# A change to a kernel

A Trainium2 kernel in Tile. Each change is traced through the code before it is run; then its result is given, and at the end why.

## The inputs

From the reference program:

~~~python
D_MODEL = 1024
BATCH = 1
SEQ = 128
DEPTH = 2
DEC_BATCH = 1
DEC_SEQ = 512
PAST_LEN = 128
GRID_W = 64
HEAD_DIM = 64
N_MOD = 6
EPS = 1e-6
ROPE_BASE = 10000.0
NEG = -1e30
MLA_HEADS = 12
Q_LORA = 384
KV_LORA = 256
QK_NOPE = 64
QK_ROPE = 32
V_DIM = 64
MLA_SCALE = (QK_NOPE + QK_ROPE) ** -0.5
MLA_QBLOCK = 128
POOL_WINDOWS = (2, 4, 8, 16)
POOL_GROUP = D_MODEL // 16
POOL_DIM = 4 * POOL_GROUP
NA_HEADS = 8
NA_KH_MAX = 8
NA_KW = 16
NA_QCB = 16
NA_KCB = 32
SWA_HEADS = 8
SWA_KV_HEADS = 2
SWA_GROUP = SWA_HEADS // SWA_KV_HEADS
SWA_WINDOW = 128
SWA_BLOCK = 128
D_FF = 2816
CONV_W = 3
EVEN_IN = Q_LORA + KV_LORA + QK_ROPE + POOL_DIM
ODD_IN = 3 * NA_HEADS * HEAD_DIM + (SWA_HEADS + 2 * SWA_KV_HEADS) * HEAD_DIM
MIX_WIDTH = MLA_HEADS * V_DIM + POOL_DIM
N_EVEN = (DEPTH + 1) // 2
N_ODD = DEPTH // 2
kernel_name = 'hybrid_diffusion_trunk_step'
~~~

The reference program's inputs, by name, type and shape:

~~~text
x_prompt: float32 [1, 128, 1024]
x_sample: float32 [1, 512, 1024]
cache_mla_latent: float32 [1, 1, 128, 288]
cache_na_kv: float32 [1, 1, 128, 2, 8, 64]
cache_swa_kv: float32 [1, 1, 128, 2, 2, 64]
c: float32 [1, 1024]
c_ctx: float32 [1024]
w_mod: float32 [2, 1024, 6144]
b_mod: float32 [2, 6144]
norm_mix: float32 [2, 1024]
norm_ffn: float32 [2, 1024]
norm_final: float32 [1024]
w_in_even: float32 [1, 1024, 928]
mla_q_norm: float32 [1, 384]
mla_kv_norm: float32 [1, 256]
w_uq: float32 [1, 384, 1152]
w_ukv: float32 [1, 256, 1536]
w_pool: float32 [1, 4, 64, 64]
pool_scale: float32 [1, 256]
w_out_even: float32 [1, 1024, 1024]
w_in_odd: float32 [1, 1024, 2304]
na_rpb: float32 [1, 8, 15, 31]
swa_sink: float32 [1, 8]
w_out_odd: float32 [1, 1024, 1024]
w_up: float32 [2, 1024, 5632]
conv_w: float32 [2, 3, 5632]
conv_b: float32 [2, 5632]
w_down: float32 [2, 2816, 1024]
~~~

## The kernel

This version passes the check below. Parts that the changes do not touch are left out, as marked.

~~~python
from collections import deque
from contextlib import ExitStack
import numpy as np
import concourse.bass as bass
from concourse import mybir
F32 = mybir.dt.float32
F32R = mybir.dt.float32r
AF = mybir.ActivationFunctionType
ALU = mybir.AluOpType
AX = mybir.AxisListType
PSUM = bass.MemoryType.PSUM
DRAM = bass.MemoryType.DRAM
P = 128
D = 1024
KT = 8
NS = 512
NP = 128
W = 642
PO = 513
EPS = 1e-6
DFF = 2816
NFF = 22
CHUNKS = ((0, 8), (8, 16), (16, 22))
MH = 12
NEG = -1e30
def Fv(ap):
    return ap.bitcast(F32)
HALF = ((0, 322), (322, 642))
PE = mybir.EngineType.PE
ENGINES = {PE, mybir.EngineType.Activation, mybir.EngineType.DVE, mybir.EngineType.Pool}
class Trunk:
    def __init__(self, tc, i, o):
        self.tc, self.nc, self.i, self.o = tc, tc.nc, i, o
        self.uid = 0
        self.jobs = deque()
        self.done = set()
        self.ready = deque()
        self.since = 0
    def T(self, pool, tag, shape, dt=F32, bufs=1):
        self.uid += 1
        return pool.tile(shape, dt, tag=tag, name=f"{tag}_{self.uid}", bufs=bufs)
    def pool(self, name, **kw):
        return self.tc.tile_pool(name=name, bufs=1, reuse_waits="tile", **kw)
    def PS(self, tag):
        banks, n = self.ptags[tag]
        return self.T(self.pt, tag, [P, 512 * banks], F32, n)
    def split(self, hi, lo, src, lo_engine=None):
        self.nc.scalar.copy(hi, src)
        (lo_engine or self.nc.vector).tensor_sub(lo, src, Fv(hi))
    def load_w(self, src, n, lo_engine=None):
        raw = self.T(self.wp, "raw", [P, n], F32, 3)
        self.nc.sync.dma_start(raw, src)
        hi = self.T(self.wp, "whi", [P, n], F32R, 3)
        lo = self.T(self.wp, "wlo", [P, n], F32R, 3)
        self.split(hi, lo, raw, lo_engine)
        return hi, lo
    def mm3(self, out, terms):
        for _ in self.mm3_steps(out, terms):
            pass
    def mm3_steps(self, out, terms):
        n, k = len(terms) * 3, 0
        for ah, al, bh, bl in terms:
            for l, r in ((ah, bh), (ah, bl), (al, bh)):
                self.pe = self.nc.tensor.matmul(out, lhsT=l, rhs=r, start=k == 0, stop=k == n - 1)
                k += 1
            yield 3 * max(out.shape[1], 256) / 2400
    def proj_steps(self, ps, w, rhs, half, stride=P, off=0, m=P, order=None):
        hi, lo = w
        c0, c1 = HALF[half]
        out = ps[:m, 512 - 322 + c0 : 512 - 322 + c1]
        terms = []
        for k in order or range(len(rhs[half])):
            rh, rl = rhs[half][k]
            a = slice(k * stride + off, k * stride + off + m)
            terms.append((hi[:, a], lo[:, a], rh, rl))
        yield from self.mm3_steps(out, terms)
    def proj_half(self, *a, **kw):
        for _ in self.proj_steps(*a, **kw):
            pass
    def proj(self, w, rhs, **kw):
        ps = self.PS("mm")
        for half in range(2):
            self.proj_half(ps, w, rhs, half, **kw)
        return ps[: kw.get("m", P), 190:832]
    def acts(self):
        return [[None] * KT, [None] * KT]
    def act(self, half):
        w = HALF[half][1] - HALF[half][0]
        return tuple(self.T(self.hp, "h" + "ab"[half], [P, w], F32R, 16) for _ in range(2))
    def add_job(self, key, gen):
        self.jobs.append((key, gen))
    def step(self):
        key, gen = self.jobs[0]
        try:
            return next(gen)
        except StopIteration:
            self.jobs.popleft()
            self.done.add(key)
            return 0.0
    def fill(self, us):
        while us > 0 and self.jobs:
            us -= self.step()
    def need(self, key):
        while key not in self.done:
            self.step()
    def after(self, a, b):
        self.tc.add_manual_dep(a.ins, b.ins.name, mybir.DependencyInfo(mybir.DependencyClass.NoSync, mybir.DependencyReason.DATA),
                               reason="issue order")
    def start(self, pool, h):
# ... lines 110 to 117 left out
        def products(m, k):
            raw = self.T(pool, "mraw", [P, D], F32, 8)
            nc.sync.dma_start(raw, i["w_mod"][0, k * P : (k + 1) * P, m * D : (m + 1) * D])
            for b in range(2):
                c = slice(b * 512, (b + 1) * 512)
                nc.tensor.matmul(rows[m][:2, c], lhsT=self.cs[:, k, :], rhs=raw[:, c], start=k == 0, stop=k == KT - 1)
        def take(m):
            row = self.T(pool, "mrow", [2, D], F32, 2)
            nc.scalar.copy(row[:, 0:512], rows[m][:2, 0:512])
            nc.scalar.copy(row[:, 512:D], rows[m][:2, 512:D])
            return row
        def column(m, row):
            col = self.PS("b")
            for k in range(KT):
                nc.tensor.matmul(col[:, 2 * k : 2 * k + 2], lhsT=row[:, k * P : (k + 1) * P], rhs=self.eye2, start=True, stop=True)
            self.mod_bias(0, m, slice(0, KT), col[:, 0:16].rearrange("p (k v) -> p k v", v=2))
        acc = [None, None]
        for k in range(KT):
            products(1, k)
            nc.sync.dma_start(x[k], i["xT"][:, k, :])
            for half in range(2):
                acc[half] = self.add_sq(pool, f"sq{half}", x[k][:, slice(*HALF[half])], acc[half])
        row = take(1)
        products(0, 0)
        rs = [None, None]
        for half, (a, b) in enumerate(HALF):
            rs[half] = self.rs(pool, acc[half], D, b - a)
            products(0, 1 + half)
            if not half:
                column(1, row)
        ts = [list(self.norm_scale(pool, x, rs[half], half, 0, 1, 16)) for half in range(2)]
        for k in range(3, KT):
            if k > 4:
                self.first_w.append(self.load_w(i["w_in_even"][(5, 6, 0)[k - 5]], D, nc.gpsimd))
            products(0, k)
        column(0, take(0))
        for half in range(2):
            self.norm_shift(h, ts[half], half, 0, 0)
    def mod_bias(self, l, m, ks, col):
        nc = self.nc
        n = ks.stop - ks.start
        b = self.bmod[:, l, m, ks].unsqueeze(2).to_broadcast([P, n, 2])
        dst = self.mod[l][:, m, ks]
        nc.vector.tensor_tensor(out=dst, in0=col, in1=b, op=ALU.add)
        if m in (1, 4):
            g = self.gains[:, 2 * l + (m == 4), ks].unsqueeze(2).to_broadcast([P, n, 2])
            nc.vector.scalar_tensor_tensor(out=dst, in0=dst, scalar=1.0, in1=g, op0=ALU.add, op1=ALU.mult)
    def mod_step(self, pool, l, m, u, k):
        nc = self.nc
        raw = self.T(pool, "mraw", [P, 512], F32, self.mraw)
        c0 = m * D + u * 512
        nc.sync.dma_start(raw, self.i["w_mod"][l, k * P : (k + 1) * P, c0 : c0 + 512])
        if k == 0:
            self.acc = [self.T(pool, f"acc{v}", [P, 512]) for v in range(2)]
        for v in range(2):
            acc, s = self.acc[v], self.cs[:, k, v : v + 1]
            if k == 0:
                nc.scalar.activation(acc, raw, AF.Copy, scale=s)
            elif v and not self.dve_mods:
                t = self.T(pool, "mt", [P, 512], F32, 2)
                nc.scalar.activation(t, raw, AF.Copy, scale=s)
                nc.gpsimd.tensor_add(acc, acc, t)
            else:
                nc.vector.scalar_tensor_tensor(out=acc, in0=raw, scalar=s, in1=acc, op0=ALU.mult, op1=ALU.add)
        if k < KT - 1:
            return
        red = self.T(self.cp, "mred", [P, 2, 16], F32, 3)
        for v in range(2):
            tr = self.T(pool, "mt", [P, 512], F32, 2)
            nc.vector.transpose(tr, self.acc[v])
            nc.vector.tensor_reduce(out=red[:, v, :], in_=tr.rearrange("p (c i) -> p c i", i=32), op=ALU.add, axis=AX.X)
        self.ready.append((l, m, u, red))
    def mod_finish(self, ps_tag):
        while self.ready:
            l, m, u, red = self.ready.popleft()
            col = self.PS(ps_tag)
            for q in range(4):
                mm = self.nc.tensor.matmul(col[:, 0:8], lhsT=self.sel[:, q, :], rhs=red[:, :, q::4], start=q == 0, stop=q == 3)
                self.after(mm, self.pe)
            self.mod_bias(l, m, slice(4 * u, 4 * u + 4), col[:, 0:8].rearrange("p (v k) -> p k v", v=2))
    def mods(self, pool, ps_tag, n):
        for _ in range(n):
            if self.todo:
                self.mod_step(pool, *self.todo.popleft())
            self.since = 0 if not self.ready else self.since + 1
            if self.since > 4:
                self.mod_finish(ps_tag)
    def rs(self, pool, acc, d, n, ps_tag="b"):
        nc = self.nc
        v = self.PS(ps_tag)[:, 0:n]
        nc.tensor.matmul(v, lhsT=self.ones, rhs=acc, start=True, stop=True)
        r = self.T(pool, "r", [P, 322], F32, 2)[:, :n]
        q = self.T(pool, "r2", [P, 322], F32, 1)[:, :n]
        pre = nc.scalar.preload_act_table_set("natural_log_exp_and_others")
        self.after(pre, self.squared)
        ln = nc.scalar.activation(r, v, AF.Ln, scale=1.0 / d, bias=self.eps)
        self.after(ln, pre)
        nc.scalar.activation(r, r, AF.Exp, scale=-0.5)
        nc.vector.tensor_mul(q, r, r)
        nc.vector.scalar_tensor_tensor(out=q, in0=v, scalar=EPS * d, in1=q, op0=ALU.add, op1=ALU.mult)
        nc.vector.tensor_scalar(out=q, in0=q, scalar1=-0.5 / d, scalar2=1.5, op0=ALU.mult, op1=ALU.add)
        nc.vector.tensor_mul(r, r, q)
        return r
    def add_sq(self, pool, tag, src, acc, engine=None):
        sq = self.T(pool, tag, [P, 322], F32, 2 if tag == "sqz" else 3)[:, : src.shape[1]]
        self.squared = self.nc.scalar.activation(sq, src, AF.Square)
        if acc is not None:
            (engine or self.nc.vector).tensor_add(sq, acc, sq)
        return sq
    def norm_half(self, pool, h, x, acc, half, l, ms, ma, bufs=2):
        rs = self.rs(pool, acc, D, HALF[half][1] - HALF[half][0])
        self.norm_shift(h, self.norm_scale(pool, x, rs, half, l, ma, bufs), half, l, ms)
    def parts(self, half):
        c0, c1 = HALF[half]
        for v, a, b in ((0, c0, min(c1, NS)), (1, max(c0, PO), min(c1, PO + NP))):
            if b > a:
                yield v, slice(a - c0, b - c0)
    def norm_scale(self, pool, x, rs, half, l, ma, bufs):
        c0, c1 = HALF[half]
        for k in range(KT):
            t = self.T(pool, "nt", [P, 322], F32, bufs)
            for v, c in self.parts(half):
                self.nc.vector.scalar_tensor_tensor(out=t[:, c], in0=x[k][:, c0:c1][:, c], scalar=self.mod[l][:, ma, k, v : v + 1],
                                                    in1=rs[:, c], op0=ALU.mult, op1=ALU.mult)
            yield t
    def norm_shift(self, h, ts, half, l, ms):
        nc = self.nc
        for k, t in enumerate(ts):
            hi, lo = self.act(half)
            if half:
                nc.gpsimd.memset(Fv(hi)[:, 190:320:129], 0.0)
                nc.gpsimd.memset(Fv(lo)[:, 190:320:129], 0.0)
            for v, c in self.parts(half):
                ss = self.mod[l][:, ms, k, v : v + 1]
                nc.scalar.activation(hi[:, c], t[:, c], AF.Identity, bias=ss)
                nc.vector.scalar_tensor_tensor(out=lo[:, c], in0=t[:, c], scalar=ss, in1=Fv(hi[:, c]), op0=ALU.add, op1=ALU.subtract)
            h[half][k] = (hi, lo)
    def add_x(self, l, m, j, xt, ps, a0, a1):
        nc = self.nc
        for v, a, b in ((0, a0, min(a1, NS)), (1, max(a0, PO), min(a1, PO + NP))):
            if b > a:
                nc.vector.scalar_tensor_tensor(out=xt[:, a:b], in0=ps[:, a:b], scalar=self.mod[l][:, m, j, v : v + 1],
                                               in1=xt[:, a:b], op0=ALU.mult, op1=ALU.add)
    def out_proj(self, pool, l, oT, xsrc, after):
        nc = self.nc
        x, w, h = [], [], self.acts()
        with self.pool(f"wout{l}") as wpool:
            for half in range(2):
                acc = None
                for j in range(KT):
                    if not half:
                        xt = self.T(pool, "x", [P, W], F32, 8)
                        nc.sync.dma_start(xt, xsrc[:, j, :])
                        x.append(xt)
                        raw = self.T(self.wp, "raw", [P, D], F32, 3)
                        nc.sync.dma_start(raw, self.i["w_out"][l, j])
                        if j < 3:
                            w.append([self.T(self.wp, t, [P, D], F32R, 3) for t in ("whi", "wlo")])
                        else:
                            w.append([self.T(wpool, "wo", [P, D], F32R, 10) for _ in range(2)])
                        self.split(*w[j], raw)
                    ps = self.PS("mm")
                    self.proj_half(ps, w[j], oT, half, order=(6, 7, 0, 1, 2, 3, 4, 5) if l == 0 else range(KT))
                    self.add_x(l, 2, j, x[j], ps[:, 190:832], *HALF[half])
                    acc = self.add_sq(pool, f"sq{half}", x[j][:, slice(*HALF[half])], acc)
                    after()
                self.mod_finish("b")
                self.norm_half(pool, h, x, acc, half, l, 3, 4)
        return x, h
    def lead(self, jobs, rhs, n):
        n = min(n, len(jobs))
        first = []
        for load, _ in jobs[:n]:
            ps, w = self.PS("mm"), load()
            self.proj_half(ps, w, rhs, 0)
            first.append((ps, w))
        for j, (load, evac) in enumerate(jobs):
            if j < n:
                ps, w = first[j]
                self.proj_half(ps, w, rhs, 1)
                evac(ps[:, 190:832])
            else:
                evac(self.proj(load(), rhs))
    def ffn(self, pool, l, h, x, after, tail):
        with self.pool(f"ffn_in{l}") as pi:
            self.ffn_body(pool, pi, l, h, x, after, tail)
    def ffn_body(self, pool, pi, l, h, x, after, tail):
        nc = self.nc
        cw, cb = self.convw[:, l], self.convb[:, l]
        g, half_done = {}, {}
        def evac(f, side, ps):
            j = side * NFF + f
            u = self.T(pi, "u", [P, W], F32, 4)
            nc.scalar.activation(u, ps, AF.Identity, scale=cw[:, j, 1:2], bias=cb[:, j : j + 1])
            nc.vector.scalar_tensor_tensor(out=u[:, 1:W], in0=ps[:, 0 : W - 1], scalar=cw[:, j, 0:1], in1=u[:, 1:W],
                                           op0=ALU.mult, op1=ALU.add)
            nc.vector.scalar_tensor_tensor(out=u[:, 0 : W - 1], in0=ps[:, 1:W], scalar=cw[:, j, 2:3], in1=u[:, 0 : W - 1],
                                           op0=ALU.mult, op1=ALU.add)
            if side == 0:
                half_done[f] = u
                return
            a = half_done.pop(f)
            nc.scalar.activation(u, u, AF.Silu)
            nc.vector.tensor_mul(a, a, u)
            hi = self.T(pi, "g", [P, W], F32R, 18)
            lo = self.T(pi, "g", [P, W], F32R, 18)
            self.split(hi, lo, a)
            g[f] = (hi, lo)
            after()
        def up(f, side):
            return (lambda: self.load_w(self.i["w_up"][l, f, side], D), lambda ps: evac(f, side, ps))
        for f0, f1 in CHUNKS:
            jobs = [up(f, side) for f in range(f0, f1) for side in range(2)]
            self.lead(jobs, h, 3 if f0 == 0 else 0)
            rhs = [[tuple(t[:, slice(*HALF[half])] for t in g[f]) for f in range(f0, f1)] for half in range(2)]
            load = lambda j: self.load_w(self.i["w_down"][l, j, :, f0 * P : f1 * P], (f1 - f0) * P)
            if f1 < NFF:
                for j in range(KT):
                    ps = self.proj(load(j), rhs)
                    self.add_x(l, 5, j, x[j], ps, 0, W)
                continue
            for half in range(2):
                acc = None
                for j in range(KT):
                    ps = self.PS("mm")
                    self.proj_half(ps, load(j), rhs, half)
                    self.add_x(l, 5, j, x[j], ps[:, 190:832], *HALF[half])
                    acc = self.add_sq(pool, f"sq{half}", x[j][:, slice(*HALF[half])], acc)
                tail(half, acc)
    def mla_in(self, pool, h):
        nc, i, o = self.nc, self.i, self.o
        with self.pool("mla_in") as pa:
            z = {}
            def keep(key):
                def evac(ps):
                    t = self.T(pa, "z", [P, W], F32, 6)
                    self.last = nc.scalar.copy(t, ps)
                    z[key] = t
                    if key in ("q2", "c1"):
                        ks = [z[key[0] + str(k)] for k in range(int(key[1]) + 1)]
                        r = self.T(pa, "rs", [P, W], F32, 2)
                        for a, b in HALF:
                            acc = None
                            for t in ks:
                                acc = self.add_sq(pa, "sqz", t[:, a:b], acc)
                            nc.vector.tensor_copy(r[:, a:b], self.rs(pa, acc, P * len(ks), b - a))
                        {"q2": queries, "c1": latents}[key](ks, r)
                return evac
            def queries(ks, rs):
                for k, t in enumerate(ks):
                    nc.vector.scalar_tensor_tensor(out=t, in0=t, scalar=self.gq[:, k : k + 1], in1=rs, op0=ALU.mult, op1=ALU.mult)
                    self.split(*self.qan[k], t)
            def latents(ks, rs):
                for k, t in enumerate(ks):
                    l32 = self.T(pa, "lat32", [P, 768], F32, 2)
                    nc.sync.dma_start(l32[:, 512:640], i["lat_ctx"][:, k, :])
                    for c, d in ((slice(0, NS), slice(0, NS)), (slice(PO, PO + NP), slice(640, 768))):
                        nc.vector.scalar_tensor_tensor(out=l32[:, d], in0=t[:, c], scalar=self.gkv[:, k : k + 1], in1=rs[:, c],
                                                       op0=ALU.mult, op1=ALU.mult)
                    nc.sync.dma_start(o["lat"][:, k, :], l32[:, 640:768])
                    self.split(*self.lat[k], l32)
            def rotary(ps):
                ktab = self.T(self.wp, "raw", [32, 2, NS], F32, 3)
                nc.sync.dma_start(ktab, i["ktab"])
                kr32 = self.T(self.wp, "raw", [32, 768], F32, 3)
                nc.sync.dma_start(kr32[:, 512:640], i["kr_ctx"])
                t = self.T(pa, "rs", [P, W], F32, 2)
                nc.vector.tensor_mul(kr32[:, 0:NS], ps[0:32, 0:NS], ktab[:, 0, :])
                nc.vector.tensor_mul(t[0:32, 0:NS], ps[32:64, 0:NS], ktab[:, 1, :])
                nc.vector.tensor_add(kr32[:, 0:NS], kr32[:, 0:NS], t[0:32, 0:NS])
                nc.scalar.copy(kr32[:, 640:768], ps[0:32, PO : PO + NP])
                nc.sync.dma_start(o["kr"], kr32[:, 640:768])
                krh, krl = (self.T(self.wp, t, [32, 768], F32R, 3) for t in ("whi", "wlo"))
                self.split(krh, krl, kr32)
                for kh, kl in self.K:
                    for r in (64, 96):
                        nc.sync.dma_start(Fv(kh[r : r + 32, :]), Fv(krh))
                        nc.sync.dma_start(Fv(kl[r : r + 32, :]), Fv(krl))
            wi = lambda j: lambda: self.first_w.pop(0) if j in (5, 6, 0) else self.load_w(i["w_in_even"][j], D)
            pooled = self.pool_window(pa)
            jobs = [(wi(5), lambda ps: pooled(0, ps)), (wi(6), lambda ps: pooled(1, ps))]
            jobs += [(wi(j), keep(key)) for j, key in ((0, "c0"), (1, "c1"), (2, "q0"), (3, "q1"), (4, "q2"))]
            def with_mods(jobs):
                return [(load, lambda ps, e=evac: (e(ps), self.mods(pa, "b", 3))) for load, evac in jobs]
            self.lead(with_mods(jobs[:4]), h, 3)
            rotary(self.proj(self.load_w(i["w_kr"], 512), h, stride=64, m=64))
            self.mods(pa, "b", 3)
            self.lead(with_mods(jobs[4:]), h, 0)
            for k, m in enumerate(self.pm):
                hi, lo = (self.T(self.mp, "q", [P, W], F32R, 6) for _ in range(2))
                self.after(nc.scalar.copy(hi, m), self.last)
                nc.vector.tensor_sub(lo, m, Fv(hi))
                self.pw.append((hi, lo))
    def pool_window(self, pa):
        nc, i = self.nc, self.i
        L = 8 + NS + 8 + NP + 8
        inv = self.T(pa, "inv", [P, 2, W])
        nc.sync.dma_start(inv, i["invcnt"])
        def f(k, z):
            x = self.T(pa, "px", [P, L])
            nc.gpsimd.memset(x, 0.0)
            xs, xp = x[:, 8 : 8 + NS], x[:, 528 : 528 + NP]
            nc.scalar.copy(xs, z[:, 0:NS])
            nc.scalar.copy(xp, z[:, PO : PO + NP])
            s = self.T(pa, "ps1", [P, L])
            s2 = self.T(pa, "ps2", [P, L])
            nc.gpsimd.tensor_add(s[:, 0 : L - 1], x[:, 0 : L - 1], x[:, 1:L])
            if k == 0:
                nc.scalar.copy(s2[0:64, 0 : L - 3], s[0:64, 0 : L - 3])
                nc.gpsimd.tensor_add(s2[64:P, 0 : L - 3], s[64:P, 0 : L - 3], s[64:P, 2 : L - 1])
            else:
                nc.gpsimd.tensor_add(s2[:, 0 : L - 3], s[:, 0 : L - 3], s[:, 2 : L - 1])
                nc.gpsimd.tensor_add(s[:, 0 : L - 7], s2[:, 0 : L - 7], s2[:, 4 : L - 3])
                nc.scalar.copy(s2[0:64, 0 : L - 7], s[0:64, 0 : L - 7])
                nc.gpsimd.tensor_add(s2[64:P, 0 : L - 15], s[64:P, 0 : L - 15], s[64:P, 8 : L - 7])
            m = self.T(pa, "z", [P, W], F32, 6)
            nc.gpsimd.memset(m[:, 512:642:129], 0.0)
            for c, b, n, xx in ((slice(0, NS), 8, NS, xs), (slice(PO, PO + NP), 528, NP, xp)):
                for r, w in ((slice(0, 64), (2, 8)[k]), (slice(64, P), (4, 16)[k])):
                    nc.gpsimd.tensor_tensor(out=m[r, c], in0=s2[r, b - w // 2 : b - w // 2 + n], in1=inv[r, k, c], op=ALU.mult)
                nc.gpsimd.tensor_sub(m[:, c], m[:, c], xx)
            self.pm.append(m)
        return f
    def pool_mix(self, k, oT, tag):
        wb, (hi, lo) = self.wpool, self.pw[k]
        for half, (a, b) in enumerate(HALF):
            ps = self.PS(tag)[:, 0 : b - a]
            c = slice(k * P, (k + 1) * P)
            self.mm3(ps, [(wb[0][:, c], wb[1][:, c], hi[:, a:b], lo[:, a:b])])
            y = self.T(self.mp, "q32", [P, 322], F32, 2)[:, 0 : b - a]
            self.nc.scalar.activation(y, ps, AF.Copy, scale=self.pscale[:, k : k + 1])
            oT[half][6 + k] = self.act(half)
            self.split(*oT[half][6 + k], y)
            yield 0.4
    def put_act(self, oT, k, src, lo_engine=None):
        for half, (a, b) in enumerate(HALF):
            oT[half][k] = self.act(half)
            self.split(*oT[half][k], src[:, a:b], lo_engine)
    def fetch(self, src, n, pool=None, tags=("whi", "wlo"), bufs=3):
        raw = self.T(self.wp, "raw", [P, n], F32, 3)
        self.nc.sync.dma_start(raw, src)
        def parts():
            hi, lo = (self.T(pool or self.wp, t, [P, n], F32R, bufs) for t in tags)
            self.split(hi, lo, raw, self.nc.gpsimd)
            return hi, lo
        return parts
    def mla_k(self, pair, part):
        hi, lo = self.wk
        c0, c1 = ((0, 512), (512, 768))[part]
        ps = self.PS("tr")
        self.mm3(ps[:, 0 : c1 - c0], [(hi[:, k * P : (k + 1) * P], lo[:, k * P : (k + 1) * P],
                                       self.lat[k][0][:, c0:c1], self.lat[k][1][:, c0:c1]) for k in range(2)])
        for j in range(2):
            kh, kl = self.K[(2 * pair + j) % 3]
            self.split(kh[0:64, c0:c1], kl[0:64, c0:c1], ps[64 * j : 64 * j + 64, 0 : c1 - c0])
    def mla_q(self, hd, half):
        nc = self.nc
        if half == 0:
            self.Q[hd] = tuple(self.T(self.mp, "q", [P, W], F32R, 6) for _ in range(2))
        (a, b), (wh, wl), q = HALF[half], self.wq[hd // 2], self.Q[hd]
        ps = self.PS("tr")[:, 0 : b - a]
        off = (hd % 2) * P
        self.mm3(ps, [(wh[:, k * 256 + off : k * 256 + off + P], wl[:, k * 256 + off : k * 256 + off + P],
                       self.qan[k][0][:, a:b], self.qan[k][1][:, a:b]) for k in range(3)])
        t = self.T(self.mp, "q32", [P, 322], F32, 2)[:, 0 : b - a]
        nc.vector.tensor_mul(t, ps, self.qtab[:, a:b])
        return lambda: self.split(q[0][:, a:b], q[1][:, a:b], t, nc.gpsimd)
    def mla_v(self, pool, g, tt):
        wh, wl = self.wv
        a = slice(tt * P, (tt + 1) * P)
        ps = self.PS("tr")[:, 0:256]
        self.mm3(ps, [(self.lat[k][0][:, a], self.lat[k][1][:, a], wh[:, k * 256 : (k + 1) * 256], wl[:, k * 256 : (k + 1) * 256])
                      for k in range(2)])
        v = self.T(pool, "v", [P, 4, 2, 64], F32R, 12)
        self.split(v[:, :, 0, :], v[:, :, 1, :], ps.rearrange("p (h d) -> p h d", d=64))
        self.V[g, tt] = v
    def mla_fetch(self, pool):
        i = self.i
        wk = self.fetch(i["w_uk"][0], 256, pool, ("wkh", "wkl"), 2)
        wp = self.fetch(i["w_pool"], 256, pool, ("wkh", "wkl"), 2)
        wv = self.fetch(i["w_uv"][0], 512)
        self.wk, self.wpool, self.wv = wk(), wp(), wv()
        self.wq = {pair: self.fetch(i["w_uq"][pair], 768)() for pair in range(2)}
    def mla(self, pool, oT):
        nc, i = self.nc, self.i
        class Unit:
            pass
        def scores(u, j):
            (qh, ql), (kh, kl) = self.Q[u.hd], self.K[u.hd % 3]
            a = slice((2 * u.hf + j) * P, (2 * u.hf + j + 1) * P)
            ps = u.ps = self.PS("sc")
            for c0 in (0, 320):
                self.mm3(ps[:, 192 + c0 : 512 + c0], [(qh[:, a], ql[:, a], kh[:, c0 : c0 + 320], kl[:, c0 : c0 + 320])])
            if u.hf and j:
                a = slice(PO, PO + NP)
                self.mm3(ps[:, 832:960], [(qh[:, a], ql[:, a], kh[:, 640:768], kl[:, 640:768])])
            nc.vector.tensor_reduce(out=u.nm[:, j : j + 1], in_=ps[:, 192:832], op=ALU.max, axis=AX.X, negate=True)
            if u.hf and j:
                nc.vector.tensor_reduce(out=u.nm[:, 2:3], in_=ps[:, 832:960], op=ALU.max, axis=AX.X, negate=True)
        def exps(u, j):
            p_ = self.T(pool, "p", [P, 640], F32, 4)
            nc.scalar.activation(p_, u.ps[:, 192:832], AF.Exp, bias=u.nm[:, j : j + 1], accum_out=u.s[:, j : j + 1])
            u.p.append(p_)
            if u.hf and j:
                p_ = self.T(pool, "pp", [P, P], F32, 2)
                nc.scalar.activation(p_, u.ps[:, 832:960], AF.Exp, bias=u.nm[:, 2:3], accum_out=u.s[:, 2:3])
                u.p.append(p_)
        def normed(u, j):
            for j in (1, 2) if u.hf and j else (j,):
                nc.vector.reciprocal(u.s[:, j : j + 1], u.s[:, j : j + 1])
                p_ = u.p[j]
                nc.gpsimd.tensor_tensor(out=p_, in0=p_, in1=u.s[:, j : j + 1].to_broadcast(list(p_.shape)), op=ALU.mult)
        def turn(u, c):
            src = [u.p[j][:, kt * P : (kt + 1) * P] for kt in range(2 * c, min(2 * c + 2, 5)) for j in range(2)]
            if c == 2 and u.hf:
                src.append(u.p[2])
            tp = self.PS("tr")
            for j, p_ in enumerate(src):
                nc.tensor.transpose(tp[:, j * P : (j + 1) * P], p_, self.ident)
            n = len(src) * P
            u.t[c] = tuple(self.T(pool, "pt", [P, 512], F32R, 6) for _ in range(2))
            nc.scalar.copy(u.t[c][0][:, 0:n], tp[:, 0:n])
            return lambda: nc.vector.tensor_sub(u.t[c][1][:, 0:n], tp[:, 0:n], Fv(u.t[c][0][:, 0:n]))
        def weigh(u, c):
            if c == 0:
                u.o = self.PS("o")
            for j, kt in enumerate(range(2 * c, min(2 * c + 2, 5))):
                v = self.V[u.hd // 4, kt][:, u.hd % 4].rearrange("p a d -> p (a d)")
                for e in range(2):
                    nc.tensor.matmul(u.o[:, 0:256], lhsT=v, rhs=u.t[c][e][:, 256 * j : 256 * j + 256],
                                     start=kt == 0 and e == 0, stop=kt == 4 and e == 1)
            if c == 2 and u.hf:
                v = self.V[u.hd // 4, 5][:, u.hd % 4].rearrange("p a d -> p (a d)")
                for e in range(2):
                    nc.tensor.matmul(u.o[:, 256:384], lhsT=v, rhs=u.t[c][e][:, 256:384], start=e == 0, stop=e == 1)
        def outputs(u):
            n = 384 if u.hf else 256
            if u.hd % 2 == 0 and not u.hf:
                self.o32 = self.T(pool, "o32", [P, W], F32, 2)
                nc.gpsimd.memset(self.o32[:, 512:642:129], 0.0)
            r = (u.hd % 2) * 64
            t = self.T(pool, "ot", [64, 384])
            nc.scalar.copy(t[:, 0:n], u.o[64:128, 0:n])
            nc.vector.tensor_add(self.o32[r : r + 64, 256 * u.hf : 256 * u.hf + 256], u.o[0:64, 0:256], t[:, 0:256])
            if u.hf:
                nc.vector.tensor_add(self.o32[r : r + 64, PO : PO + NP], u.o[0:64, 256:384], t[:, 256:384])
        for part in range(2):
            self.mla_k(0, part)
        for tt in range(6):
            self.mla_v(pool, 0, tt)
        for k in range(2):
            for _ in self.pool_mix(k, oT, "tr"):
                pass
        for hd in range(2):
            for half in range(2):
                self.mla_q(hd, half)()
        loads = {}
        for pair in range(2, 6):
            loads[4 * pair - 8, 4 * pair - 6] = lambda pair=pair: self.fetch(i["w_uq"][pair], 768), lambda w, pair=pair: self.wq.update({pair: w})
        for pair in range(1, 6):
            loads[4 * pair - 6, 4 * pair - 4] = (lambda pair=pair: self.fetch(i["w_uk"][pair], 256, pool, ("wkh", "wkl"), 2),
                                                 lambda w: setattr(self, "wk", w))
        for g in range(1, 3):
            loads[8 * g - 9, 8 * g - 7] = lambda g=g: self.fetch(i["w_uv"][g], 512), lambda w: setattr(self, "wv", w)
        pending = {}
        def weights(t, when):
            for (a, b), (get, put) in sorted(loads.items()):
                if when == 0 and a == t:
                    pending[a, b] = get()
                elif when == 1 and b == t:
                    put(pending.pop((a, b))())
        for t in (-2, -1):
            weights(t, 0)
        u1 = u2 = None
        for t in range(2 * MH + 2):
# ... lines 593 to 606 left out
            if u1:
                lo = turn(u1, 0)
            if u:
                exps(u, 0)
            if u1:
                lo()
            if u:
                scores(u, 1)
                normed(u, 0)
            if u1:
                lo = turn(u1, 1)
            if u:
                exps(u, 1)
            if u1:
                lo()
            q = None
            if hd + 2 < MH:
# ... lines 624 to 638 left out
            if u2 and u2.hd % 2 and u2.hf:
                self.put_act(oT, u2.hd // 2, self.o32, nc.gpsimd)
            u2, u1 = u1, u
    def bias_table(self, pool, dpool):
        nc, i = self.nc, self.i
        r8 = pool.tile([120, 63], F32, name="rpb_sb")
        nc.sync.dma_start(r8, i["rpb"].rearrange("h d c -> (h d) c"))
        nc.vector.tensor_scalar(out=r8, in0=r8, scalar1=8.0, scalar2=None, op0=ALU.mult)
        rpb = dpool.tile([8, 15, 63], F32, name="rpb_x8")
        nc.sync.dma_start(rpb.rearrange("h d c -> (h d) c"), r8)
        tab = dpool.tile([16, 8, 15, 48], F32, name="rpb_cols")
        for qc in range(16):
            nc.sync.dma_start(tab[qc], rpb[:, :, 15 - qc : 63 - qc])
        full = dpool.tile([P, 8, 8, 48], F32, name="rpb_full")
# ... lines 653 to 655 left out
    def odd(self, pool, h, oT, bias_full, psums):
        nc, i, o = self.nc, self.i, self.o
        wi = lambda j: self.load_w(i["w_in_odd"][j], D)
        nat = lambda ap: ap.rearrange("p (r b c) -> p b r c", r=8, b=4, c=16)
        blk = lambda ap: ap.rearrange("p (b r c) -> p b r c", b=4, r=8, c=16)
        zt = lambda: self.T(pool, "z", [P, 640], F32, 3)
        self.rtab = self.T(pool, "rtab", [P, 2, NS])
        nc.sync.dma_start(self.rtab, i["rtab"])
        zt(), self.T(pool, "q", [P, 640], F32R, 4), self.T(pool, "k", [P, 768], F32R, 4)
        V = self.T(pool, "v", [P, 6, 10, 2, 64], F32R)
        raw = self.T(self.wp, "raw", [P, 10, 64], F32, 3)
        nc.sync.dma_start(raw, i["vc"])
        self.split(V[:, 4, :, 0, :], V[:, 4, :, 1, :], raw, nc.gpsimd)
        def evac(ps, is_na):
            z = zt()
            if is_na:
                nc.scalar.copy(blk(z[:, 0:NS]), nat(ps[:, 0:NS]))
            else:
                nc.scalar.copy(z[:, 0:NS], ps[:, 0:NS])
            nc.scalar.copy(z[:, NS:640], ps[:, PO : PO + NP])
            return z
        def rope(ps):
            z, y = zt(), zt()
            nc.vector.stream_shuffle(y[:, 0:NS], ps[:, 0:NS], mask=[c ^ 16 for c in range(32)])
            nc.vector.tensor_mul(z[:, 0:NS], ps[:, 0:NS], self.rtab[:, 0])
            nc.scalar.copy(z[:, NS:640], ps[:, PO : PO + NP])
            nc.gpsimd.tensor_mul(y[:, 0:NS], y[:, 0:NS], self.rtab[:, 1])
            nc.gpsimd.tensor_add(z[:, 0:NS], z[:, 0:NS], y[:, 0:NS])
            return z
# ... lines 685 to 696 left out
        def make_q(z):
            out = []
            for j in range(2):
                q = self.T(pool, "q", [P, 640], F32R, 4)
                r = slice(64 * j, 64 * j + 64)
                other = slice(64 - 64 * j, P - 64 * j)
                nc.scalar.copy(q[r], z[r])
                nc.vector.tensor_sub(q[other], z[r], Fv(q[r]))
                out.append(q)
            return out
# ... lines 707 to 721 left out
        def z_job(j, use):
            ps, w = self.PS("mm"), wi(j)
            for half in range(2):
                yield from self.proj_steps(ps, w, h, half)
            use(ps[:, 190:832])
        def use_q(key, is_na):
            def f(ps):
                zs[key] = make_q(evac(ps, True) if is_na else rope(ps))
            return f
        def use_k(key, is_na):
            def f(ps):
                z = evac(ps, True) if is_na else rope(ps)
                dst = o["na_k"][:, key[1], :] if is_na else o["sw_k"]
                nc.sync.dma_start(dst, z[:, NS:640])
                zs[key] = make_k(z, 2 * key[1] if is_na else 8)
            return f
# ... lines 738 to 748 left out
        self.done |= {("k", 0), ("q", 0)}
        def bias_of(pa, hd):
            bt = self.bias[hd % 2]
            braw = self.T(self.wp, "raw", [P, 8, 48], F32, 3)
            nc.sync.dma_start(braw, bias_full[:, hd])
            for v0, d0, n, m0 in ((0, 1, 2, 0), (3, 0, 3, 2), (7, 0, 2, 5)):
                nc.gpsimd.tensor_tensor(out=bt[:, v0 : v0 + n],
                                        in0=braw[:, :, 16 * d0 : 16 * (d0 + n)].rearrange("p r (v c) -> p v r c", c=16),
                                        in1=self.nmask[:, m0 : m0 + n].rearrange("p v (r c) -> p v r c", c=16), op=ALU.add)
            fl = bt.rearrange("p v r c -> p (v r c)")
            return [fl[:, 0:384], fl[:, 256:768], fl[:, 256:768], fl[:, 768:1152]]
# ... lines 760 to 784 left out
        def turn(u, kt):
            q0, q1 = (0, 4) if kt == 4 else (max(0, kt - 1), min(4, kt + 2))
            tp = self.PS("tr")
            for j, b in enumerate(range(q0, q1)):
                c = u["at"][b][kt]
                nc.tensor.transpose(tp[:, j * P : (j + 1) * P], u["p"][b][:, c : c + P], self.ident)
            n = (q1 - q0) * P
            ph = self.T(pool, "pt", [P, 512], F32R, 6)[:, 0:n]
            pl = self.T(pool, "pt", [P, 512], F32R, 6)[:, 0:n]
            self.split(ph, pl, tp[:, 0:n])
            u[kt] = (ph, pl, slice(q0 * P, q1 * P))
# ... lines 796 to 836 left out
        def prompt_turn(u):
            tp = self.PS("tr")
            for j in range(2):
                nc.tensor.transpose(tp[:, j * P : (j + 1) * P], u["pp"][:, j], self.ident)
            ph = self.T(pool, "pt", [P, 512], F32R, 6)[:, 0:256]
            pl = self.T(pool, "pt", [P, 512], F32R, 6)[:, 0:256]
            self.split(ph, pl, tp[:, 0:256])
            u["pt"] = (ph, pl)
        def prompt_weigh(u):
            ops = self.PS("tr")
            for j in range(2):
                v = V[:, 5, u["pv"][j]].rearrange("p a d -> p (a d)")
                for e in range(2):
                    nc.tensor.matmul(ops[:, j * P : (j + 1) * P], lhsT=v, rhs=u["pt"][e][:, j * P : (j + 1) * P], start=e == 0, stop=e == 1)
            t = self.T(pool, "ot", [64, NS])[:, 0:256]
            nc.scalar.copy(t, ops[64:128, 0:256])
            for j in range(2):
                nc.vector.tensor_add(u["po"][64 * j : 64 * j + 64, PO : PO + NP], ops[0:64, j * P : (j + 1) * P], t[:, j * P : (j + 1) * P])
        def run(pa, heads, prev, masks_of):
            for hd in heads:
# ... lines 857 to 863 left out
                Q = zs[("q", pr)]
                lh = hd % 8
                K = zs[("k", pr)][hd % 2] if na else zs["ksw"][lh // 4]
# ... lines 867 to 882 left out
                if u["last"]:
                    KK = zs[("k", pr)] if na else [K, K]
# ... lines 885 to 921 left out
    def psums(self, spec):
        st = ExitStack()
        self.uid += 1
        self.pt = st.enter_context(self.pool(f"psum{self.uid}", space=PSUM))
        self.ptags = spec
        return st
    def run(self):
        tc, nc, i, o = self.tc, self.nc, self.i, self.o
        with ExitStack() as st:
# ... lines 931 to 933 left out
            dpool = st.enter_context(tc.tile_pool(name="dram", bufs=1, space=DRAM))
            def const(name, shape, queue=nc.gpsimd):
                t = cp.tile(shape, F32, name=name)
                queue.dma_start(t, i[name])
                return t
# ... lines 939 to 944 left out
            self.ones = cp.tile([P, P], F32, name="ones")
            nc.vector.memset(self.ones, 1.0)
            self.eps = cp.tile([P, 1], F32, name="eps")
            nc.vector.memset(self.eps, EPS)
            self.mod = [cp.tile([P, 6, KT, 2], F32, name=f"mod{l}") for l in range(2)]
            xd = dpool.tile([P, KT, W], F32, name="x_mid")
# ... lines 951 to 962 left out
            self.nsink = cp.tile([P, 8], F32, name="nsink")
# ... lines 964 to 982 left out
            with self.psums(wide), self.pool("ffn0") as pool:
# ... lines 984 to 988 left out
                nh = self.acts()
                def tail(half, acc):
                    if half:
                        for k in range(KT):
                            nc.sync.dma_start(xd[:, k, :], x[k])
                    self.mod_finish("b")
                    self.norm_half(pool, nh, x, acc, half, 1, 0, 1)
# ... lines 996 to 999 left out
            with self.psums(wide), self.pool("ffn1") as pool:
                x, h = self.out_proj(pool, 1, oT, xd, lambda: None)
                def tail(half, acc):
                    a, b = HALF[half]
                    rs = self.rs(pool, acc, D, b - a)
                    for k in range(KT):
                        y = self.T(pool, "y", [P, 322], F32, 4)[:, 0 : b - a]
                        nc.vector.scalar_tensor_tensor(out=y, in0=x[k][:, a:b], scalar=self.gains[:, 4, k : k + 1], in1=rs,
                                                       op0=ALU.mult, op1=ALU.mult)
                        nc.sync.dma_start(o["y"][:, k, a:b], y)
                self.ffn(pool, 1, h, x, lambda: None, tail)
def _rope(n, r, grid=64):
    half, nf = r // 2, r // 4
    t = np.arange(n)
    f = (10000.0 ** (-np.arange(nf, dtype=np.float32) / np.float32(nf))).astype(np.float32)
    cos = np.zeros((r, n), np.float32)
    sin = np.zeros((r, n), np.float32)
    for j in range(r):
        pos = (t // grid if j < half else t % grid).astype(np.float32)
        ang = pos * f[j % nf]
        cos[j] = np.cos(ang)
        sin[j] = np.sin(ang) * (-1.0 if (j % half) < nf else 1.0)
    return cos, sin
# ... lines 1023 to 1043 left out
    inv = np.zeros((P, 2, W), np.float32)
    for g, w in enumerate((2, 4, 8, 16)):
        for n, c0 in ((NS, 0), (NP, PO)):
# ... lines 1047 to 1064 left out
def _cols(w, idx=None):
    if idx is not None:
        w = w[:, idx]
    k, m = w.shape
    return w.reshape(k // P, P, m).transpose(1, 0, 2).reshape(P, -1)
def _vec(v):
    v = v.reshape(*v.shape[:-1], -1, P)
    return np.moveaxis(v, -1, 0)
# ... lines 1073 to 1085 left out
    tiles = [384 + ar(128), 512 + ar(128), ar(128), 128 + ar(128), 256 + ar(128), 672 + ar(128), 800 + ar(128)]
# ... lines 1087 to 1096 left out
    wp = g("w_pool")[0]
# ... lines 1098 to 1123 left out
_OUTS = {"y": (P, KT, W), "lat": (P, 2, P), "kr": (32, P), "na_k": (P, 4, P), "na_v": (P, 512), "sw_k": (P, P), "sw_v": (P, P)}
def kernel(**inputs):
# ... lines 1126 to 1130 left out
    for name, v in {**_layout(inputs), **_constants()}.items():
        v = np.ascontiguousarray(v)
        arrays[f"in_{name}_dram"] = v
        ins[name] = nc.dram_tensor(f"in_{name}_dram", v.shape, mybir.dt.from_np(v.dtype), kind="ExternalInput").ap()
    for name, shape in _OUTS.items():
        outs[name] = nc.dram_tensor(f"out_{name}_dram", shape, F32, kind="ExternalOutput").ap()
# ... lines 1137 to 1142 left out
    lat = np.concatenate([tok(r["lat"]), r["kr"].T], 1)
# ... lines 1144 to 1149 left out
~~~

## The check

Each version is built for the chip and then run in the instruction-level simulator with its race detector on. The run must end, and the outputs must be finite and agree with the reference within bounds. A version can fail by a data race, a semaphore race, a deadlock, NaN or inf, wrong values, a read of memory that it has not written, or a refusal by the build. The simulator fills memory that was never written with NaN and refuses most reads of bytes that still belong to an earlier tile. Tile gives a tile its slot at its first write; tiles of one tag take their slots in the order in which the code first writes them, while other ready work may be reordered; a deadlock over slots is found when the kernel is built.

## Change 1, to the kernel above

~~~diff
--- before.py
+++ after.py
@@ -219,7 +219,7 @@
         nc.vector.tensor_mul(r, r, q)
         return r
     def add_sq(self, pool, tag, src, acc, engine=None):
-        sq = self.T(pool, tag, [P, 322], F32, 2 if tag == "sqz" else 3)[:, : src.shape[1]]
+        sq = self.T(pool, tag, [P, 322], F32, 4 if tag == "sqz" else 3)[:, : src.shape[1]]
         self.squared = self.nc.scalar.activation(sq, src, AF.Square)
         if acc is not None:
             (engine or self.nc.vector).tensor_add(sq, acc, sq)
@@ -347,62 +347,67 @@
     def mla_in(self, pool, h):
         nc, i, o = self.nc, self.i, self.o
         with self.pool("mla_in") as pa:
-            z = {}
+            pooled = self.pool_window(pa)
+            ktab = self.T(pa, "ktab", [32, 2, NS])
+            nc.sync.dma_start(ktab, i["ktab"])
+            kr32 = self.T(pa, "kr32", [32, 768])
+            nc.sync.dma_start(kr32[:, 512:640], i["kr_ctx"])
+            ctx = self.T(pa, "ctx", [P, 2, P])
+            nc.sync.dma_start(ctx, i["lat_ctx"])
+            z, acc = {}, {}
             def keep(key):
+                kind, k = key[0], int(key[1])
                 def evac(ps):
-                    t = self.T(pa, "z", [P, W], F32, 6)
+                    t = self.T(pa, "z", [P, W], F32, 5)
                     self.last = nc.scalar.copy(t, ps)
                     z[key] = t
-                    if key in ("q2", "c1"):
-                        ks = [z[key[0] + str(k)] for k in range(int(key[1]) + 1)]
-                        r = self.T(pa, "rs", [P, W], F32, 2)
-                        for a, b in HALF:
-                            acc = None
-                            for t in ks:
-                                acc = self.add_sq(pa, "sqz", t[:, a:b], acc)
-                            nc.vector.tensor_copy(r[:, a:b], self.rs(pa, acc, P * len(ks), b - a))
-                        {"q2": queries, "c1": latents}[key](ks, r)
+                    for half, c in enumerate(HALF):
+                        acc[kind, half] = self.add_sq(pa, "sqz", t[:, slice(*c)], acc.get((kind, half)))
+                    if key not in ("q2", "c1"):
+                        return
+                    for half, (a, b) in enumerate(HALF):
+                        rs = self.rs(pa, acc[kind, half], P * (k + 1), b - a)
+                        for j in range(k + 1):
+                            t, g = z[kind + str(j)][:, a:b], (self.gq if kind == "q" else self.gkv)[:, j : j + 1]
+                            nc.vector.scalar_tensor_tensor(out=t, in0=t, scalar=g, in1=rs, op0=ALU.mult, op1=ALU.mult)
+                            (queries if kind == "q" else latents)(half, j, t)
                 return evac
-            def queries(ks, rs):
-                for k, t in enumerate(ks):
-                    nc.vector.scalar_tensor_tensor(out=t, in0=t, scalar=self.gq[:, k : k + 1], in1=rs, op0=ALU.mult, op1=ALU.mult)
-                    self.split(*self.qan[k], t)
-            def latents(ks, rs):
-                for k, t in enumerate(ks):
-                    l32 = self.T(pa, "lat32", [P, 768], F32, 2)
-                    nc.sync.dma_start(l32[:, 512:640], i["lat_ctx"][:, k, :])
-                    for c, d in ((slice(0, NS), slice(0, NS)), (slice(PO, PO + NP), slice(640, 768))):
-                        nc.vector.scalar_tensor_tensor(out=l32[:, d], in0=t[:, c], scalar=self.gkv[:, k : k + 1], in1=rs[:, c],
-                                                       op0=ALU.mult, op1=ALU.mult)
-                    nc.sync.dma_start(o["lat"][:, k, :], l32[:, 640:768])
-                    self.split(*self.lat[k], l32)
+            def queries(half, k, t):
+                hi, lo = self.qan[k]
+                self.split(hi[:, slice(*HALF[half])], lo[:, slice(*HALF[half])], t)
+            def latents(half, k, t):
+                hi, lo = self.lat[k]
+                c0 = HALF[half][0]
+                if half == 0:
+                    self.split(hi[:, 512:640], lo[:, 512:640], ctx[:, k, :])
+                for v, c in self.parts(half):
+                    n = c.stop - c.start
+                    d = slice(c0, c0 + n) if v == 0 else slice(640, 768)
+                    self.split(hi[:, d], lo[:, d], t[:, c])
+                    if v:
+                        nc.sync.dma_start(o["lat"][:, k, :], t[:, c])
             def rotary(ps):
-                ktab = self.T(self.wp, "raw", [32, 2, NS], F32, 3)
-                nc.sync.dma_start(ktab, i["ktab"])
-                kr32 = self.T(self.wp, "raw", [32, 768], F32, 3)
-                nc.sync.dma_start(kr32[:, 512:640], i["kr_ctx"])
-                t = self.T(pa, "rs", [P, W], F32, 2)
+                t = self.T(pa, "krt", [32, NS])
                 nc.vector.tensor_mul(kr32[:, 0:NS], ps[0:32, 0:NS], ktab[:, 0, :])
-                nc.vector.tensor_mul(t[0:32, 0:NS], ps[32:64, 0:NS], ktab[:, 1, :])
-                nc.vector.tensor_add(kr32[:, 0:NS], kr32[:, 0:NS], t[0:32, 0:NS])
+                nc.vector.tensor_mul(t, ps[32:64, 0:NS], ktab[:, 1, :])
+                nc.vector.tensor_add(kr32[:, 0:NS], kr32[:, 0:NS], t)
                 nc.scalar.copy(kr32[:, 640:768], ps[0:32, PO : PO + NP])
                 nc.sync.dma_start(o["kr"], kr32[:, 640:768])
-                krh, krl = (self.T(self.wp, t, [32, 768], F32R, 3) for t in ("whi", "wlo"))
-                self.split(krh, krl, kr32)
-                for kh, kl in self.K:
+                first = self.K[0]
+                self.split(first[0][64:96, :], first[1][64:96, :], kr32)
+                for j, pair in enumerate(self.K):
                     for r in (64, 96):
-                        nc.sync.dma_start(Fv(kh[r : r + 32, :]), Fv(krh))
-                        nc.sync.dma_start(Fv(kl[r : r + 32, :]), Fv(krl))
+                        for src, dst in zip(first, pair):
+                            if j or r > 64:
+                                nc.sync.dma_start(Fv(dst[r : r + 32, :]), Fv(src[64:96, :]))
             wi = lambda j: lambda: self.first_w.pop(0) if j in (5, 6, 0) else self.load_w(i["w_in_even"][j], D)
-            pooled = self.pool_window(pa)
-            jobs = [(wi(5), lambda ps: pooled(0, ps)), (wi(6), lambda ps: pooled(1, ps))]
-            jobs += [(wi(j), keep(key)) for j, key in ((0, "c0"), (1, "c1"), (2, "q0"), (3, "q1"), (4, "q2"))]
-            def with_mods(jobs):
-                return [(load, lambda ps, e=evac: (e(ps), self.mods(pa, "b", 3))) for load, evac in jobs]
-            self.lead(with_mods(jobs[:4]), h, 3)
+            jobs = [(wi(5), lambda ps: pooled(0, ps), 4), (wi(6), lambda ps: pooled(1, ps), 4)]
+            jobs += [(wi(j), keep(key), n) for j, key, n in ((0, "c0", 4), (1, "c1", 4), (2, "q0", 4), (3, "q1", 0), (4, "q2", 0))]
+            jobs = [(load, lambda ps, e=evac, n=n: (e(ps), self.mods(pa, "b", n))) for load, evac, n in jobs]
+            self.lead(jobs[:4], h, 3)
             rotary(self.proj(self.load_w(i["w_kr"], 512), h, stride=64, m=64))
-            self.mods(pa, "b", 3)
-            self.lead(with_mods(jobs[4:]), h, 0)
+            self.mods(pa, "b", 4)
+            self.lead(jobs[4:], h, 0)
             for k, m in enumerate(self.pm):
                 hi, lo = (self.T(self.mp, "q", [P, W], F32R, 6) for _ in range(2))
                 self.after(nc.scalar.copy(hi, m), self.last)
@@ -411,9 +416,9 @@
     def pool_window(self, pa):
         nc, i = self.nc, self.i
         L = 8 + NS + 8 + NP + 8
-        inv = self.T(pa, "inv", [P, 2, W])
-        nc.sync.dma_start(inv, i["invcnt"])
         def f(k, z):
+            inv = self.T(pa, "inv", [P, W])
+            nc.sync.dma_start(inv, i["invcnt"][:, k, :])
             x = self.T(pa, "px", [P, L])
             nc.gpsimd.memset(x, 0.0)
             xs, xp = x[:, 8 : 8 + NS], x[:, 528 : 528 + NP]
@@ -423,18 +428,18 @@
             s2 = self.T(pa, "ps2", [P, L])
             nc.gpsimd.tensor_add(s[:, 0 : L - 1], x[:, 0 : L - 1], x[:, 1:L])
             if k == 0:
-                nc.scalar.copy(s2[0:64, 0 : L - 3], s[0:64, 0 : L - 3])
+                nc.gpsimd.tensor_copy(s2[0:64, 0 : L - 3], s[0:64, 0 : L - 3])
                 nc.gpsimd.tensor_add(s2[64:P, 0 : L - 3], s[64:P, 0 : L - 3], s[64:P, 2 : L - 1])
             else:
                 nc.gpsimd.tensor_add(s2[:, 0 : L - 3], s[:, 0 : L - 3], s[:, 2 : L - 1])
                 nc.gpsimd.tensor_add(s[:, 0 : L - 7], s2[:, 0 : L - 7], s2[:, 4 : L - 3])
-                nc.scalar.copy(s2[0:64, 0 : L - 7], s[0:64, 0 : L - 7])
+                nc.gpsimd.tensor_copy(s2[0:64, 0 : L - 7], s[0:64, 0 : L - 7])
                 nc.gpsimd.tensor_add(s2[64:P, 0 : L - 15], s[64:P, 0 : L - 15], s[64:P, 8 : L - 7])
-            m = self.T(pa, "z", [P, W], F32, 6)
+            m = self.T(pa, "pm", [P, W], F32, 2)
             nc.gpsimd.memset(m[:, 512:642:129], 0.0)
             for c, b, n, xx in ((slice(0, NS), 8, NS, xs), (slice(PO, PO + NP), 528, NP, xp)):
                 for r, w in ((slice(0, 64), (2, 8)[k]), (slice(64, P), (4, 16)[k])):
-                    nc.gpsimd.tensor_tensor(out=m[r, c], in0=s2[r, b - w // 2 : b - w // 2 + n], in1=inv[r, k, c], op=ALU.mult)
+                    nc.gpsimd.tensor_tensor(out=m[r, c], in0=s2[r, b - w // 2 : b - w // 2 + n], in1=inv[r, c], op=ALU.mult)
                 nc.gpsimd.tensor_sub(m[:, c], m[:, c], xx)
             self.pm.append(m)
         return f
@@ -493,11 +498,9 @@
         self.V[g, tt] = v
     def mla_fetch(self, pool):
         i = self.i
-        wk = self.fetch(i["w_uk"][0], 256, pool, ("wkh", "wkl"), 2)
-        wp = self.fetch(i["w_pool"], 256, pool, ("wkh", "wkl"), 2)
-        wv = self.fetch(i["w_uv"][0], 512)
-        self.wk, self.wpool, self.wv = wk(), wp(), wv()
-        self.wq = {pair: self.fetch(i["w_uq"][pair], 768)() for pair in range(2)}
+        wk, wv, wp = self.fetch(i["w_uk"][0], 256), self.fetch(i["w_uv"][0], 512), self.fetch(i["w_pool"], 256)
+        self.wk, self.wv, self.wpool = wk(), wv(), wp()
+        self.wq = {pair: self.fetch(i["w_uq"][pair], 768) for pair in range(2)}
     def mla(self, pool, oT):
         nc, i = self.nc, self.i
         class Unit:
@@ -568,8 +571,9 @@
         for k in range(2):
             for _ in self.pool_mix(k, oT, "tr"):
                 pass
-        for hd in range(2):
-            for half in range(2):
+        self.wq = {pair: w() for pair, w in self.wq.items()}
+        for half in range(2):
+            for hd in range(2):
                 self.mla_q(hd, half)()
         loads = {}
         for pair in range(2, 6):
~~~

### Trace

1. The diff, hunk by hunk.
 - `add_sq`: tag `sqz` goes from 2 to 4 slots.
 - `mla_in`: `ktab`, `kr32` and `ctx` become own tiles, loaded first; `z` has 5 slots; squares are summed per projection in `acc[kind, half]`; normalising goes half by half, in place in `z`; `lat32` and `rs` tags go.
 - `rotary`: `krt` is the scratch tile; the split writes `self.K[0]` rows 64 to 95 directly, and DMAs copy from there.
 - Jobs: mod counts become 4,4,4,4, 4 (rotary), 4,0,0.
 - `pool_window`: `inv` per k, two copies moved to GpSimd, result tag `pm` with 2 slots.
 - `mla_fetch`: `wk`, `wv`, `wp` all under `whi`/`wlo`; the `wq` splits are deferred.
 - `mla`: materialises `wq` after `pool_mix`; loop order of `mla_q` swapped.

2. Do four `sqz` slots suffice? c0 writes A, B. c1 writes C and D, then `tensor_add(sq, acc, sq)` reads A and B. `rs` reads C and D. q0 takes A's and B's slots, q1 takes C's and D's, whose matmul readers come earlier in the code. q2 takes q0's slots after q1's adds. No slot waits on a later instruction. The keys `(kind, half)` keep c and q apart. Closes.

3. Is `z` enough at 5? c0, c1, q0, q1, q2 are exactly five tiles, and the pooled results moved to `pm`, two tiles in two slots, both read at the end. No `z` slot is reused.

4. Do the in-place products damage the sums? For q2 both halves' squares are issued before the first `scalar_tensor_tensor`, and earlier tiles were squared in earlier evacs. Each half writes only `[:, a:b]`. The divisor is `P * (k + 1)`: 384 for q2, 256 for c1, as before. Column 512 comes from zeroed activations, so v is 0, and the `eps` bias keeps `Ln` finite.

5. Do the latent columns close? Half 0: `parts(0)` gives v=0, slice(0,322), destination 0:322, plus the context at 512:640. Half 1: v=0 gives slice(0,190), n=190, destination 322:512; v=1 gives slice(191,319), n=128, destination 640:768. Total 322+190+128+128 = 768. The output DMA reads t[:, 191:319], which is global 513 to 640. All bytes are written and correct. `ctx` is [P, 2, 128]; the former indexing by k in 0, 1 fits it, though `_layout` is partly left out.

6. Activation table order: `pre` follows `self.squared`, which is the square of half 1 for both calls of `rs`. That square depends only on `z` and an `sqz` slot, so there is no cycle.

7. Rotary inputs. `kr32` columns 512:640 come from DMA, 0:512 from the products, 640:768 from the copy. `t` is [32, 512]; `tensor_mul(t, ps[32:64, ...], ktab[:, 1, :])` has one PSUM and one SBUF input. `tensor_add(kr32, kr32, t)` has both SBUF inputs at partition 0. These are legal.

8. The split: `self.split(first[0][64:96, :], first[1][64:96, :], kr32)`. It expands to `nc.scalar.copy(hi, src)` with source partitions 0:32 and output 64:96; a single input, so no pair to compare. It then runs `nc.vector.tensor_sub(lo, src, Fv(hi))` with lo at partition 64, in0 = `kr32` at partition 0 and in1 = `first[0][64:96, :]` at partition 64. Is either input in PSUM? `kr32` is `self.T(pa, "kr32", [32, 768])` from `pa`, a pool opened without `space=PSUM`, so SBUF. `self.K` tiles are DMA destinations in this same function (`dma_start(Fv(dst[r : r + 32, :]), ...)`), and DMA cannot reach PSUM, so SBUF as well.

9. What does that mean? The two SBUF inputs of one VectorE `tensor_tensor` start at partitions 0 and 64, quadrants 0 and 2. The Trainium skill's VectorE page ("VectorE: DVE Perf Modes") states that the compiler back end compares the start partitions of the SBUF inputs of `tensor_tensor` and refuses the instruction with NCC_IBIR297 when they differ. Tile's extra waits guard against the hang of such an instruction, but they do not change its operands, so the refusal stands.

10. Is this a form the old code had? The old split wrote `krh`, `krl` of 32 rows at partition 0 and moved them by DMA: inputs at 0 and 0. `mla_k` splits to `kh[0:64]` from `ps[64 * j ...]`, but that source is PSUM. `make_q` subtracts `z[r]` and `Fv(q[r])`, both from r. The changed line is a new form.

11. The copying DMAs: j=0 copies only r=96, j=1,2 copy both, for hi and lo, giving 2+4+4 = 10. Sources are rows 64:96 of `K[0]`, never overwritten by these DMAs. Closes.

12. `pool_window`: `inv` has one slot; k=1's DMA waits for k=0's GpSimd reads, which need nothing later. The slices `s2[r]`, `inv[r]`, `m[r]` all share partition starts. The two moved copies have SBUF operands only, legal on GpSimd. Closes.

13. Mods: formerly 8 × 3 = 24 steps, now 6 × 4 = 24, a multiple of 8, so no `acc0`/`acc1` group is split across pools. `mod_finish` may drain later, but the same three `mred` slots hold the three results.

14. `mla_fetch`: `whi` order is wk, wv, wp, wq0, wq1. wq0 needs wk free, wq1 needs wv free; `mla_k(0, part)`, the six `mla_v` and both `pool_mix` precede the `w()` calls. Two raw tiles stay held, of three, and the intervening printed code takes no `raw`. `Q[hd]` is created at half 0, before half 1 uses it; with four `pw` tiles in `q`, Q[1] reuses slots already read by `pool_mix(0)`. Closes.

15. Space in `pa`, bytes per partition: z −2568, pm +5136, sqz +2576, inv −2568, rs −5136, lat32 −6144, ktab +4096, kr32 +3072, ctx +1024, krt +2048: +1536. The total cannot be formed, since `run` is partly left out.

16. Weighing: data flow, slots and column sums all close. The single fault is the `tensor_sub` of step 8, with SBUF inputs at partitions 0 and 64. It is independent of schedule and is met at the build, before any simulation. The forecast is a refusal by the build.

Verdict before the run: the build refuses it (chance of passing: 9 in 100).

### Result

The version passed the check.

## Why change 1 passed

A near version deadlocked:

~~~text
DeadlockException: Deadlock detected!
Tile sqz_175_791 (needed by I-792, InstActivation from kernel.py::223) is waiting for a slot of tag 'sqz' of pool 'mla_in' (bufs=2); all of that tag's slots are held by sqz_161_706, sqz_162_708.
Tile z_227_1163 (needed by I-1164, InstTensorCopy from kernel.py::362) is waiting for a slot of tag 'z' of pool 'mla_in' (bufs=6); all of that tag's slots are held by z_141_586, z_152_649, z_160_704, z_174_789, z_206_1016, z_220_1100.
Tile raw_299_1443 (needed by I-1444, InstDMACopy from kernel.py::463) is waiting for a slot of tag 'raw' of pool 'weights' (bufs=3); all of that tag's slots are held by raw_250_1245, raw_251_1247, raw_298_1441.
[cut]
~~~

From that version to this one:

~~~diff
--- before.py
+++ after.py
@@ -220,5 +220,5 @@
         return r
     def add_sq(self, pool, tag, src, acc, engine=None):
-        sq = self.T(pool, tag, [P, 322], F32, 2 if tag == "sqz" else 3)[:, : src.shape[1]]
+        sq = self.T(pool, tag, [P, 322], F32, 4 if tag == "sqz" else 3)[:, : src.shape[1]]
         self.squared = self.nc.scalar.activation(sq, src, AF.Square)
         if acc is not None:
@@ -359,5 +359,5 @@
                 kind, k = key[0], int(key[1])
                 def evac(ps):
-                    t = self.T(pa, "z", [P, W], F32, 6)
+                    t = self.T(pa, "z", [P, W], F32, 5)
                     self.last = nc.scalar.copy(t, ps)
                     z[key] = t
@@ -436,5 +436,5 @@
                 nc.gpsimd.tensor_copy(s2[0:64, 0 : L - 7], s[0:64, 0 : L - 7])
                 nc.gpsimd.tensor_add(s2[64:P, 0 : L - 15], s[64:P, 0 : L - 15], s[64:P, 8 : L - 7])
-            m = self.T(pa, "z", [P, W], F32, 6)
+            m = self.T(pa, "pm", [P, W], F32, 2)
             nc.gpsimd.memset(m[:, 512:642:129], 0.0)
             for c, b, n, xx in ((slice(0, NS), 8, NS, xs), (slice(PO, PO + NP), 528, NP, xp)):
~~~

The tightest place is the running sum in `mla_in`. The c0 evacuation leaves two live `sqz` tiles, one per half, in `acc[kind, half]`. In c1, `activation(sq, src, AF.Square)` must write a new tile before `tensor_add(sq, acc, sq)` can read the old one for the last time. With `bufs=2` this is a cycle. The near version's message names it: `sqz_175_791` waits while `sqz_161_706` and `sqz_162_708` hold both slots. The release of `sqz_161_706` needs the add that needs `sqz_175_791`. The z and raw waits in that message are likely consequences, since c0's and c1's `z` tiles cannot finish `latents`.

`4 if tag == "sqz"` gives c1 both its tiles. The c1 adds then free c0's pair for q0, the `rs` matmuls free c1's pair for q1, and q1's adds free q0's pair for q2. By this count three slots would also do, which is not run. The older code needed only two, because each half's sum was finished before the next half began.

The deciding rule comes from the message and the code: a first write needs a free slot, and a slot is free only after its tile's last access. A deadlock found at build reaches no chip.

The trace in hindsight. Step 9 went wrong, and step 16 rested on it. For `tensor_sub(lo, src, Fv(hi))`, with `kr32` at partition 0 and `first[0][64:96, :]` at partition 64, it took the back end's NCC_IBIR297 refusal as settled for this check, and the verdict left only 9 in 100 for a pass. The operand reading is right, but the run was not refused. The VectorE page speaks of the compiler back end; the pass shows that this check's build did not refuse the instruction.

The clue was in step 9 itself: Tile makes later VectorE instructions that could hang with this one wait for it. That means Tile accepts the instruction, so the refusal needed more support before the verdict rested on it.

Step 2 had closed the real risk correctly. The byte sum of 1536, the 24 mod steps and the 10 copying DMAs recount correctly.

To carry over. When a change interleaves several running sums under one tag, count the sums live at once plus the new tile written before the old one's last read. For SBUF inputs of one VectorE instruction in different quadrants, keep the refusal that the VectorE page states apart from what Tile and this check accept.
